# A change to a kernel

A Trainium2 kernel in raw Bass. Each change is traced through the code before it is run; then its result is given, and at the end why.

## The inputs

From the reference program:

~~~python
D_MODEL = 1024
BATCH = 1
SEQ = 256
DEPTH = 2
CHUNK = 64
Q_BLOCK = 128
N_HEADS = 4
HEAD_DIM = 128
BRANCH_W = N_HEADS * HEAD_DIM
RET_DK = HEAD_DIM
RET_DV = HEAD_DIM
GLA_DK = HEAD_DIM // 2
GLA_DV = HEAD_DIM
GLA_LOWRANK = 16
GLA_TAU = 16.0
FOX_D = HEAD_DIM
N_BRANCH = 3
D_FF = 2816
CONV_W = 3
ROPE_BASE = 10000.0
EPS = 1e-6
IN_SPLITS = (
    N_HEADS * RET_DK, N_HEADS * RET_DK, N_HEADS * RET_DV, N_HEADS * RET_DV,
    N_HEADS * GLA_DK, N_HEADS * GLA_DK, N_HEADS * GLA_DV, GLA_LOWRANK, N_HEADS * GLA_DV,
    N_HEADS * FOX_D, N_HEADS * FOX_D, N_HEADS * FOX_D, N_HEADS,
)
IN_W = sum(IN_SPLITS)
F32 = jnp.float32
D_PLE = 256
N_EVEN = (DEPTH + 1) // 2
N_ODD = DEPTH // 2
A_HEADS = 8
A_KV_HEADS = 2
A_GROUP = A_HEADS // A_KV_HEADS
A_HEAD_DIM = 64
A_WIDTH = A_HEADS * A_HEAD_DIM
A_KV_WIDTH = A_KV_HEADS * A_HEAD_DIM
A_WINDOW = 128
A_PREV_CHUNKS = A_WINDOW // CHUNK
B_WIDTH = 512
B_BLOCKS = 8
B_BLOCK = B_WIDTH // B_BLOCKS
B_CONV = 4
RG_C = 8.0
def setup_inputs(seed=0):
    out = dict(first_inputs(seed))
    for name, value in second_inputs(seed + 1).items():
        if name != "x":
            out[name + "_2"] = value
    return out
def setup_inputs(seed=0):
    import zlib
    import numpy as np
    out = dict(_drawn_inputs(seed))
    spreads = {}
    factors = {'norm1_g': 6.695,
     'norm2_g': 7.818,
     'b_gla_a': 8.0,
     'b_fox_f': 8.0,
     'ret_norm_g': 8.0,
     'gla_norm_g': 8.0,
     'q_norm_g': 8.0,
     'k_norm_g': 8.0,
     'b_mg': 8.0,
     'b_conv': 8.0,
     'ple_bg_2': 8.0,
     'a_sinks_2': 8.0,
     'b_conv_b_2': 4.963,
     'b_ba_2': 64.0,
     'b_bx_2': 49.691,
     'c_norm_g_2': 25.766}
    for name, (base, spread) in spreads.items():
        noise = np.random.default_rng([zlib.crc32(name.encode()), seed]).standard_normal(out[name].shape)
        drawn = base * np.exp(spread * noise) if base else spread * noise
        out[name] = jnp.asarray(drawn.astype(out[name].dtype))
    for name, factor in factors.items():
        out[name] = (out[name] * factor).astype(out[name].dtype)
    return out
~~~

## The kernel

This version passes the check below. Parts that the changes do not touch are left out, as marked.

~~~python
import itertools
import math
from contextlib import ExitStack
import numpy as np
import concourse.bass as bass
from concourse import mybir
P = 128
T = 256
D = 1024
KD = D // P
DEPTH = 2
FF = 2816
KF = FF // P
HEADS = 4
CH = 64
# ... lines 16 to 20 left out
A_HEADS = 8
C_HEADS = 8
LEVELS = 7
# ... lines 24 to 99 left out
def vector_columns():
# ... lines 101 to 107 left out
    sizes += [("sinks", A_HEADS), ("b_conv_w", 16), ("b_conv_b", 4), ("b_ba", 4), ("b_bx", 4),
              ("b_lam", 4), ("c_conv_w", 4 * 24), ("c_a_log", 1), ("c_dt", 1), ("c_g", 1)]
# ... lines 110 to 117 left out
TABA = [("bias", A_HEADS * T)]
TABC = [("causal_t", P), ("strict", P), ("level", LEVELS * P), ("sel_c", C_HEADS * P)]
# ... lines 120 to 137 left out
        key = key if isinstance(key, tuple) else (key,)
# ... lines 139 to 144 left out
    def wait_ge(self, *a):
        return self
    def then_inc(self, *a):
        return self
    def matmul(self, *a, **k):
        return self
# ... lines 151 to 197 left out
def weave(main, filler, finished):
    for _ in main:
        finished.add(next(filler, None))
def until(filler, finished, name):
    while name not in finished:
        step = next(filler, "end")
        if step == "end":
            break
        finished.add(step)
def beside(*chains):
    for steps in itertools.zip_longest(*chains):
        yield
def slower(chain, n):
    for i in itertools.count():
        step = next(chain, "end") if i % n == 0 else None
        if step == "end":
# ... lines 214 to 219 stand in the diff
    until(filler, finished, "cv2")
    weave(front(0, "start"), filler, finished)
    weave(front(0, "levels"), slower(filler, 2), finished)
    until(filler, finished, "cv6")
    weave(beside(states(0), front(1, "norm"), ), slower(filler, 4), finished)
# ... lines 225 to 231 stand in the diff
FILL_ONE = [("small", 0, None), ("rk", 0, None), ("rk", 2, "rk"), ("rv", "tokens", "rv"), ("rg", 0, None),
            ("rg", 2, "rg"), ("gq", 0, "gq"), ("gk", 0, "gk"), ("gv", "tokens", "gv"), ("gg", 0, None),
            ("gg", 2, "gg"), ("fq", 0, None), ("fq", 2, "fq"), ("fk", 0, None), ("fk", 2, "fk"),
            ("fv", "tokens", "fv")]
BLOCKS_C = [("cq", 0), ("cq", 2)] + [(name, m0 + m) for name, m0 in (("ck", 0), ("cv", 0), ("cq", 4), ("ck", 4), ("cv", 4),
# ... lines 237 to 244 left out
def build(nc, ins, out_ap, stages):
# ... lines 246 to 298 left out
    with ctx:
# ... lines 300 to 304 left out
        M = Signal(semaphore("products_done"))
        HI = Signal(semaphore("weights_rounded"))
        LO = Signal(semaphore("weights_remaindered"))
        S = Signal(semaphore("scalar_results"))
        V = Signal(semaphore("vector_results"))
# ... lines 310 to 325 left out
        col = sb("col", [P, 64])
# ... lines 327 to 342 left out
        def vcol(name, i=0, n=1, rows=P):
            a, _ = vec_at[name]
            return vec[0:rows, a + i:a + i + n]
        eps_col, ln_eps_col, one_col, ln_eps4_col = (col[:, i:i + 1] for i in range(60, 64))
# ... lines 347 to 356 left out
        norm.y0, norm.rows = ar.get(TT, D), ar.get(2, D)
        norm.diag = norm.rows[:, 1, :].rearrange("p (a b) -> p a b", a=KD)
        norm.grow = norm.rows[:, 0, :]
# ... lines 360 to 384 left out
        one.rows, one.rows2, one.small = ar.get(T), ar.get(T), ar.get(64)
# ... lines 386 to 397 left out
        ab.bias = heads_of(ar.get(widths(TABA)), A_HEADS)
# ... lines 399 to 402 left out
        ab.S, ab.E, ab.small, ab.sc = ar.get(2048), ar.get(2048), ar.get(64), ar.get(8, 384)
        ab.val = heads_of(ab.S[:, 0:1024])
        cc = Views()
        ar = Area(work)
        cc.tab, cc.at = ar.get(widths(TABC)), columns(TABC)
        cc.q, cc.k, cc.v = (ar.get(8, T) for _ in range(3))
        cc.rows, cc.cols = ar.get(4, T), ar.get(TT, 24)
        cc.buf = [ar.get(10 * 512) for _ in range(2)]
        cc.z_part = ar.get(T)
        spare = cc.buf[1]
        cc.pad = [spare[:, i * 518:(i + 1) * 518].rearrange("p (a t) -> p a t", a=2) for i in range(2)]
        cc.con = [spare[:, 1036 + i * 512:1548 + i * 512].rearrange("p (a t) -> p a t", a=2) for i in range(2)]
        cc.ekd, cc.ones = spare[0:8, 2060:2060 + T], spare[0:8, 2060 + T:2060 + T + P]
        cc.beta, cc.gsum, cc.eg, cc.gneg = (cc.rows[0:8, i, :] for i in range(4))
        cc.egc, cc.bec, cc.ekc = ([cc.cols[:, t, 8 * i:8 * i + 8] for t in range(TT)] for i in range(3))
        def CC(name):
            a, w = cc.at[name]
# ... lines 420 to 425 stand in the diff
            v.vt, v.U, v.X, v.Xt, v.T1 = (heads_of(cc.buf[half][:, at + i * 512:at + (i + 1) * 512]) for i in range(5))
            v.kb = v.um0 = v.st = v.X
            v.dec = v.um = v.T1
            v.kt = v.qg = v.U
            v.att = heads_of(cc.v[:, 4 * half + 2 * t:4 * half + 2 * t + 2, :].rearrange("p a t -> p (a t)"))
            v.h0, v.hs, v.tk = 4 * half, slice(4 * half, 4 * half + 4), slice(t * P, (t + 1) * P)
            return v
        chains = {(half, t): chain_views(half, t) for half in range(2) for t in range(TT)}
        cc.sq = [[heads_of(cc.buf[half][:, i * 1024:(i + 1) * 1024]) for i in range(2)] for half in range(2)]
        cc.rs = [cc.buf[half][:, 2048:2048 + T] for half in range(2)]
        HEAD_NORM = {}
# ... lines 437 to 444 left out
        for sec, l, n in (("start", 0, 1), ("wo0", 0, 2), ("down0", 1, 1), ("wo1", 1, 2)):
            gain_of[sec], shift_of[sec] = col[:, 8 * n:8 * n + 8], mods[l][:, 24 * n - 24:24 * n - 16]
# ... lines 447 to 449 left out
        for sec, (l, i) in LN_SITES.items():
            gain_of[sec], shift_of[sec] = vcol(f"ln_g{l}{i}", 0, KD), vcol(f"ln_b{l}{i}", 0, KD)
# ... lines 452 to 458 left out
        def tensor(pe):
            users, seen = [None] * 8, [-1]
            pools, turn = {"all": range(8), "fill": range(3), "chain": range(3, 8), "rows": range(4), "end": range(4, 8)}, {}
            def take(key, signal, *freed, at=None, pool="all"):
                i = pools[pool][turn.get(pool, 0) % len(pools[pool])] if at is None else at
                turn[pool] = turn.get(pool, 0) + (at is None)
                if users[i] is not None:
                    pe.wait_ge(*users[i][0][users[i][1]])
                users[i], bank_of[key] = (signal, freed), i
                return psum[i]
# ... lines 469 to 485 left out
            def project(sec, pair, nk, ms, signal, *freed, operand=None):
                ms = list(ms)
                for i in range(0, len(ms), 2):
                    t = take((sec, ms[i]), signal, *freed, ms[i])
# ... lines 490 to 495 left out
            def project_early(sec, pair, signals, operand):
                ts = [take((sec, 2 * i), *signals[i]) for i in range(2)]
# ... lines 498 to 503 left out
            def project_tokens(sec, pair, n):
                ts = [take((sec, t), S, sec, t) for t in range(TT)]
# ... lines 506 to 527 left out
            def row_steps(sec, pair, nk, operand, pool="all"):
                acc = {(t, n): take(("acc", sec, t, n), V, "x", sec, t, n, pool=pool) for t in range(TT) for n in range(2)}
# ... lines 530 to 560 left out
            def turn_tokens(sec, t, n, banks, src):
                for k in range(4 * n, 4 * n + 4):
                    mm = pe.transpose(halves(banks[k // 2])[:, k % 2, t * P:(t + 1) * P], src[:, t, k * P:(k + 1) * P],
                                      B("ident"))
                    if k % 2:
                        mm.then_inc(*M("turned", sec, t, k // 2))
            def site(sec, between=None):
                plain = sec in ("down1", "pg0")
                banks = [take(("turn", sec, i), V, "h" if plain else "y32", sec, 2 * i + 1) for i in range(4)]
# ... lines 570 to 575 left out
            def gate_rows(sec):
                pe.wait_ge(*V["diag", sec])
                for n in range(2):
                    t = take(("grow", sec, n), S, "grow", sec, n)
                    for j in range(4):
                        mm = pe.matmul(t[:, j * P:(j + 1) * P], B("ones"), norm.diag[:, 4 * n + j, :], start=True,
                                       stop=True)
                    mm.then_inc(*M("grow", sec, n))
            def head_norm(tag, pool="all"):
                x, tmp, rows, sel = HEAD_NORM[tag]
                yield
                t = take(("hn_sum", tag), S, "hn_root", tag, pool=pool)
                pe.wait_ge(*S["hn_sq", tag])
                for h in range(4):
                    mm = pe.matmul(t[0:4, 0:T], B("pick")[:, 8 - h:12 - h], tmp[:, h, :], start=h == 0, stop=h == 3)
                mm.then_inc(*M("hn_sum", tag))
                yield
            def spread(tag, h, pool="all"):
                x, tmp, rows, sel = HEAD_NORM[tag]
                t = take(("hn", tag, h), V, "hn", tag, h, pool=pool)
                pe.wait_ge(*V["hn_rows", tag])
                for j in range(2):
                    mm = pe.matmul(halves(t)[:, j, :], sel[0:4, h + j, :], rows[0:4, 0:T], start=True, stop=True)
                mm.then_inc(*M("hn", tag, h))
            def values(tag, heads, vals, sc, signal, *freed):
                for h in range(heads):
                    if h % 2 == 0:
                        t = take((tag, h), signal, *freed, h)
                    o = halves(t)[:, h % 2, :]
                    pe.matmul(o, vals(h, 0), sc[:, h, 0:T], start=True, stop=False)
                    mm = pe.matmul(o[:, P:T], vals(h, 1), sc[:, h, T:T + P], start=False, stop=True)
                    if h % 2 == 1:
                        mm.then_inc(*M(tag, h - 1))
            def softmax_scores(tag, heads, it, score):
                width, per = P * (it + 1), 4 if it == 0 else 2
                for h0 in range(0, heads, per):
                    t = take((tag, "s", it, h0), V, tag, "s", it, h0)
                    v = t[:, :].rearrange("p (h w) -> p h w", h=per)
                    for h in range(h0, h0 + per):
                        mm = score(h, v[:, h - h0, :], width)
                    mm.then_inc(*M(tag, "s", it, h0))
                    yield
            def softmax_turned(tag, heads, it, E):
# ... lines 619 to 623 left out
                for i in range(0, len(pieces), 4):
                    t = take((tag, "t", it, i), S, tag, "t", it, i)
                    for n, (h, jt) in enumerate(pieces[i:i + 4]):
                        mm = pe.transpose(t[:, n * P:(n + 1) * P], Ev[:, h, jt * P:(jt + 1) * P], B("ident"))
                    mm.then_inc(*M(tag, "t", it, i))
# ... lines 629 to 669 left out
            def gla(l):
                t = take(("gla_z", l), V, "gla_z", l)
                pe.wait_ge(*S[f"small{l}", 0])
                for j in range(2):
                    mm = pe.matmul(halves(t)[:, j, :], one.wa2[32:48, j * P:(j + 1) * P], one.rows[32:48, :],
                                   start=True, stop=True)
                mm.then_inc(*M("gla_z", l))
# ... lines 677 to 679 left out
                for h in range(4):
                    j, lo = h // 2, (h % 2) * 64
                    t = take(("gla_s", l, h), V, "gla_s", l, h)
                    for n in range(4):
                        q = one.gq[lo:lo + 64, j, n * CH:(n + 1) * CH]
                        mm = pe.matmul(t[:, n * CH:(n + 1) * CH], one.kw[n][lo:lo + 64, j, 0:P], q, start=True,
                                       stop=True)
                        if n >= 2:
                            c = T + (n - 2) * CH
                            mm = pe.matmul(t[:, c:c + CH], one.kw[n][lo:lo + 64, j, P:T], q, start=True, stop=True)
                    mm.then_inc(*M("gla_s", l, h))
# ... lines 691 to 700 left out
            def fox(l):
# ... lines 702 to 709 left out
                for it in range(TT):
                    def score(h, o, width, it=it):
                        for c in range(0, width, P):
# ... lines 713 to 716 left out
                            mm = pe.matmul(o[:, w], cum[:, it * P:(it + 1) * P], one.sel[0:4, h, :], start=False,
                                           stop=True)
                        return mm
# ... lines 720 to 729 left out
            def mixer_one(l):
                project_early(f"rq{l}", h_pair, [(S, f"rq{l}", 0), (S, f"rq{l}", 2)], lambda k: V["h", "down0" if l else "start", k])
                finished, filler = set(), filling_one(l)
                until(filler, finished, "rv")
                weave(retention(l), filler, finished)
                until(filler, finished, "gg")
                weave(gla(l), filler, finished)
                until(filler, finished, "all")
                filler = filling_gates(l)
                weave(fox(l), filler, finished)
                until(filler, finished, "all")
# ... lines 741 to 760 left out
            def block(at, freed):
                sec, m = at
                t = take((sec, m), *freed)
# ... lines 764 to 775 left out
            def mixer_ab():
# ... lines 777 to 791 left out
                def recurrence():
# ... lines 793 to 798 left out
                    for w0, name in ((0, "ga"), (4, "gi")):
                        for j in range(0, 4, 2):
                            t = take((name, j), S, name, j)
                            for i in range(2):
                                mm = pe.matmul(halves(t)[:, i, :], ab.wg[:, w0 + j + i, :], ab.cv[:, j + i, :],
                                               start=True, stop=True)
                            mm.then_inc(*M(name, j))
# ... lines 806 to 809 left out
                weave(attention(), filler, finished)
                until(filler, finished, "all")
                rows_product("abo", g_pair, KD, lambda k: V["ya", k // 2 * 2] if k < 4 else V["yb", (k - 4) // 2 * 2])
                site("abo")
            def mixer_c():
                def filling():
                    for i, (name, m) in enumerate(BLOCKS_C):
                        if i < 2:
                            continue
                        t = take((name, m), S, "c_z" if name == "cz" else "c_pad", name, m, pool="fill")
# ... lines 820 to 831 left out
                def decays():
                    yield
                    yield
                    t = take("c_cols", S, "c_cols", pool="chain")
                    pe.wait_ge(*S["c_ekd"])
                    for i in range(TT):
                        for n, src in enumerate((cc.eg, cc.beta, cc.ekd)):
                            c = 24 * i + 8 * n
                            mm = pe.transpose(t[:, c:c + 8], src[:, i * P:(i + 1) * P], B("ident")[0:8, 0:8])
                    mm.then_inc(*M("c_cols"))
                    pe.wait_ge(s_tab, TABLES["c"])
                    yield
                def four(key, fn, *freed, pool="chain"):
                    t = take(key, *freed, pool=pool)
                    for j in range(4):
                        mm = fn(j, t[:, j * P:(j + 1) * P])
                    mm.then_inc(*M(*key))
                def mm_of(lhsT, rhs):
                    return lambda j, o: pe.matmul(o, lhsT(j), rhs(j), start=True, stop=True)
                def turn_of(src):
                    return lambda j, o: pe.transpose(o, src(j), B("ident"))
                def front(half, part_of):
                    h0 = 4 * half
                    if part_of == "norm":
                        yield
                        t = take(("qk_sum", half), S, "qk_root", half, pool="chain")
                        for i, name in enumerate(("cq", "ck")):
                            pe.wait_ge(*S["qk_sq", half, name])
                            for h in range(4):
                                r = 4 * i + h
                                mm = pe.matmul(t[0:8, 0:T], B("pick")[:, 8 - r:16 - r], cc.sq[half][i][:, h, :],
                                               start=r == 0, stop=r == 7)
                        mm.then_inc(*M("qk_sum", half))
                        yield
                        pe.wait_ge(*V["qk_rows", half])
                        for i, name in enumerate(("cq", "ck")):
                            for j in range(0, 4, 2):
                                t = take(("qk", half, name, j), V, "qk", half, name, j, pool="chain")
                                for n in range(2):
                                    mm = pe.matmul(halves(t)[:, n, :], cc.sel[0:8, 4 * i + j + n, :], cc.rs[half][0:8, :],
                                                   start=True, stop=True)
                                mm.then_inc(*M("qk", half, name, j))
                        yield
                    elif part_of == "start":
                        for t in range(TT):
                            c, v = (half, t), chains[half, t]
                            pe.wait_ge(*S["c_conv", "cv", h0 + 2])
                            four(("c_vt", c), turn_of(lambda j: cc.v[:, h0 + j, v.tk]), S, "c_vt", c)
                            four(("c_kb", c), mm_of(lambda j: cc.sel[0:8, h0 + j, :], lambda j: cc.beta[:, v.tk]), V, "c_kb", c)
# ... lines 881 to 884 left out
                            four(("c_diff", c), diff, V, "c_dec", c)
                            yield
                        for t in range(TT):
                            c, v = (half, t), chains[half, t]
                            pe.wait_ge(*V["c_kb", c])
                            four(("c_att", c), mm_of(lambda j: cc.k[:, h0 + j, v.tk], lambda j: cc.q[:, h0 + j, v.tk]),
                                 V, "c_att", c)
                            four(("c_u", c), mm_of(lambda j: cc.k[:, h0 + j, v.tk], lambda j: v.kb[:, j, :]), V, "c_u", c)
                            yield
                    else:
                        for t in range(TT):
                            c, v = (half, t), chains[half, t]
                            pe.wait_ge(*V["c_xt", c, 0])
                            four(("c_X", c), turn_of(lambda j: v.Xt[:, j, :]), S, "c_X", c)
                        yield
                        for n in range(1, LEVELS):
                            for t in range(TT):
                                c, v = (half, t), chains[half, t]
                                pe.wait_ge(*V["c_um", c, n])
                                if n == 1:
                                    pe.wait_ge(*S["c_X", c])
                                four(("c_T", c, n), mm_of(lambda j: v.um[:, j, :], lambda j: v.X[:, j, :]), S, "c_T", c, n)
                            yield
                            for t in range(TT):
# ... lines 909 to 919 stand in the diff
                    c, d = (half, 0), (half, 1)
                    pe.wait_ge(*V["c_xt", c, LEVELS - 1])
                    four(("c_n", c), mm_of(lambda j: v.Xt[:, j, :], lambda j: v.vt[:, j, :]), S, "c_n", c)
                    four(("c_kt", half), turn_of(lambda j: cc.k[:, h0 + j, v.tk]), S, "c_kt", half)
                    four(("c_qg", half), mm_of(lambda j: cc.sel[0:8, h0 + j, :], lambda j: cc.eg[:, w.tk]), V, "c_qg", half)
                    yield
                    pe.wait_ge(*S["c_kt", half])
                    four(("c_st", half), mm_of(lambda j: v.kt[:, j, :], lambda j: v.vt[:, j, :]), S, "c_st", half)
                    pe.wait_ge(*S["c_n", c])
                    four(("c_o", c), mm_of(lambda j: v.T1[:, j, :], lambda j: v.att[:, j, :]), S, "c_o", c)
                    yield
                    pe.wait_ge(*S["c_st", half])
                    four(("c_ks", half), mm_of(lambda j: cc.k[:, h0 + j, w.tk], lambda j: v.st[:, j, :]), V, "c_ks", half)
                    yield
                    pe.wait_ge(*V["c_v", half])
                    four(("c_n", d), mm_of(lambda j: w.Xt[:, j, :], lambda j: w.vt[:, j, :]), S, "c_n", d)
                    yield
                    pe.wait_ge(*S["c_n", d])
                    def both(j, o):
                        pe.matmul(o, v.st[:, j, :], w.qg[:, j, :], start=True, stop=False)
                        return pe.matmul(o, w.T1[:, j, :], w.att[:, j, :], start=False, stop=True)
                    four(("c_o", d), both, S, "c_o", d)
                    yield
                def out(half):
                    pool = "end" if half else "chain"
# ... lines 945 to 951 stand in the diff
                    pass
                site("cwo")
            def p_projection(l):
                g = [group_at(f"pp{l}", k) for k in range(2)]
                pe.wait_ge(*V["h", "p", l])
                pe.wait_ge(*LO[g[1]])
                seen[0] = g[1]
                for t in range(TT):
                    for n in range(2):
                        out = take(("pp", l, t, n), S, "pv", l, t, n, at=bank_of["acc", f"f2d{l}", t, n])
# ... lines 962 to 974 left out
            def per_layer(l):
# ... lines 976 to 978 left out
                for t in range(TT):
                    for n in range(2):
                        acc[t, n] = take(("acc", sec, t, n), S, "sg", sec, t, n)
# ... lines 982 to 1024 left out
        def scalar(act):
            cut, before = [0], []
            def go(out, in_, f, *key, bias=0.0, scale=1.0):
                act.wait_ge(*S.newest())
                act.activation(out, in_, f, bias=bias, scale=scale).then_inc(*S(*key))
# ... lines 1030 to 1039 left out
            def whole(key):
                return psum[bank_of[key]][:, :]
# ... lines 1042 to 1052 left out
            def tokens_out(sec, out, n):
                for t in range(TT):
                    act.wait_ge(*W[sec, t])
                    go(out[:, t, 0:n], whole((sec, t))[:, 0:n], ACT.Copy, sec, t)
            def evacuate(sec, m):
# ... lines 1058 to 1065 left out
                elif name == "small":
                    act.wait_ge(*W[sec, m])
                    go(one.rows[0:48, :], whole((sec, m))[0:48, 0:T], ACT.Copy, sec, m)
                elif name == "mg":
# ... lines 1070 to 1072 left out
                    for j in range(2):
                        go(one.gates[:, m + j, :], halves((sec, m))[:, j, :], ACT.Sigmoid, sec, m,
                           bias=vcol(f"b_mg{l}", m + j))
# ... lines 1076 to 1087 left out
                elif sec == "cab":
                    act.wait_ge(*W[sec, m])
                    go(cc.rows[0:8, 0, :], whole((sec, m))[0:8, 0:T], ACT.Sigmoid)
                    go(cc.rows[0:8, 1, :], whole((sec, m))[32:40, 0:T], ACT.Copy, sec)
                    S.also(sec, m)
            def begin_c(i):
# ... lines 1094 to 1101 left out
                for j in range(2):
                    go(cn[:, j, :], pd[:, j, 3:T + 3], ACT.Identity, "c_con", sec, m,
                       scale=vcol("c_conv_w", 72 + ("cq", "ck", "cv").index(sec) * 8 + m + j))
# ... lines 1105 to 1116 left out
            def site(sec, nk, between=None):
# ... lines 1118 to 1120 left out
                if sec in eps_of:
                    for t in range(TT):
                        act.wait_ge(*V["spread", sec, t])
                        go(norm.std[t], norm.square[t] if sec not in LN_SITES else norm.mean_var[t][:, 1:2], ACT.Sqrt,
                           "std", sec, t, bias=eps_of[sec])
                        act.wait_ge(*V["root", sec, t])
                        for n in range(2):
                            go(norm.y0[:, t, n * 512:(n + 1) * 512], x_tok[:, t, n * 512:(n + 1) * 512], ACT.Identity,
                               "y0", sec, t, n, bias=norm.shift[t] if sec in LN_SITES else 0.0, scale=norm.root[t])
# ... lines 1130 to 1140 left out
            def gate_rows(sec):
                for n in range(2):
                    act.wait_ge(*M["grow", sec, n])
                    go(norm.grow[:, n * 512:(n + 1) * 512], whole(("grow", sec, n)), ACT.Copy, "grow", sec, n)
            def head_norm(tag, eps=EPS, scale=1.0):
                x, tmp, rows, sel = HEAD_NORM[tag]
# ... lines 1147 to 1149 left out
                go(rows[0:4, 0:T], whole(("hn_sum", tag))[0:4, 0:T], ACT.Sqrt, "hn_root", tag,
                   bias=eps_col[0:4, :], scale=scale)
# ... lines 1152 to 1202 left out
            def gla(l):
# ... lines 1204 to 1208 left out
                go(t3, t3, ACT.Ln, "gla_ln", l, bias=one_col)
                for j in range(2):
                    act.wait_ge(*V["gla_d", l, j])
                    c4 = one.t_a[:, 512 + j * T:512 + (j + 1) * T].rearrange("p (n i) -> p n i", n=4)
                    go(ends[:, j, :].unsqueeze(2), c4[:, :, CH - 1:CH], ACT.Exp)
                go(t3, t3, ACT.Exp, "gla_e", l)
# ... lines 1215 to 1225 left out
            def fox(l):
# ... lines 1227 to 1229 left out
                go(t1, t1, ACT.Ln, "fox_ln", l, bias=one_col[0:4, :])
# ... lines 1231 to 1248 left out
            def mixer_one(l):
                come(f"rq{l}", 0, 2)
                finished, filler = set(), filling_one(l)
                until(filler, finished, "rv")
                settle()
                weave(retention(l), filler, finished)
                until(filler, finished, "gg")
                settle()
                weave(gla(l), filler, finished)
                until(filler, finished, "all")
                settle()
                filler = filling_gates(l)
                weave(fox(l), filler, finished)
                until(filler, finished, "all")
# ... lines 1263 to 1271 left out
            def conv_ffn(l):
                for n, (u, g) in enumerate(conv_blocks(l)):
# ... lines 1274 to 1279 left out
                    for j in range(2):
                        f = 2 * n + j
                        go(cv[:, j, :], halves(u)[:, j, :], ACT.Identity, "conv", l, n,
                           bias=vcol(f"b_conv{l}", f), scale=vcol(f"w_conv{l}", 2 * KF + f))
# ... lines 1284 to 1303 left out
            def mixer_ab():
# ... lines 1305 to 1319 left out
                def recurrence():
# ... lines 1321 to 1325 left out
                    for name, dst, bias in (("ga", ab.ga, "b_ba"), ("gi", ab.gi, "b_bx")):
                        for j in range(0, 4, 2):
                            act.wait_ge(*M[name, j])
                            for i in range(2):
                                go(dst[:, j + i, :], halves((name, j))[:, i, :], ACT.Sigmoid, name, j,
                                   bias=vcol(bias, j + i))
                        yield
                    y = col[:, 24:28]
                    go(y, vcol("b_lam", 0, 4), ACT.Abs)
                    go(y, y, ACT.Exp, "ab_lam", scale=-1.0)
# ... lines 1336 to 1338 left out
                    go(ab.ga, ab.ga, ACT.Exp, "ab_a", scale=-1.0)
# ... lines 1340 to 1346 left out
                weave(attention(), filler, finished)
                until(filler, finished, "all")
# ... lines 1349 to 1351 left out
            def mixer_c():
# ... lines 1353 to 1368 left out
                    yield
                round_weights(limit(end_of["cq", 0] - 2))
                round_weights(limit(end_of["cab", 0] - 2))
                begin_c(0)
                evacuate("cab", 0)
                finished, filler = set(), filling()
# ... lines 1375 to 1383 stand in the diff
                    act.wait_ge(*V["c_ekd"])
                    go(cc.ekd, cc.ekd, ACT.Exp, "c_ekd")
                    yield
                    act.wait_ge(*M["c_cols"])
                    go(cc.cols, whole("c_cols")[:, 0:48].rearrange("p (a w) -> p a w", a=TT), ACT.Copy, "c_cols")
                    yield
                def front(half, part_of):
                    h0 = 4 * half
                    if part_of == "norm":
# ... lines 1393 to 1396 left out
                        go(cc.rs[half][0:8, :], whole(("qk_sum", half))[0:8, 0:T], ACT.Sqrt, "qk_root", half,
                           bias=eps_col[0:8, :], scale=float(P))
                        yield
                        yield
                    elif part_of == "start":
                        for t in range(TT):
# ... lines 1403 to 1405 left out
                            for j in range(4):
                                go(v.vt[:, j, :], heads_of(whole(("c_vt", c)))[:, j, :], ACT.Copy, "c_vt", c,
                                   scale=cc.bec[t][:, h0 + j:h0 + j + 1])
                            act.wait_ge(*V["c_dec", c])
                            go(v.dec, v.dec, ACT.Exp, "c_dexp", c)
# ... lines 1411 to 1413 left out
                    else:
                        for t in range(TT):
                            c, v = (half, t), chains[half, t]
                            act.wait_ge(*M["c_X", c])
                            go(v.X, heads_of(whole(("c_X", c))), ACT.Copy, "c_X", c)
                        yield
                        for n in range(1, LEVELS):
                            for t in range(TT):
                                c, v = (half, t), chains[half, t]
                                act.wait_ge(*M["c_T", c, n])
                                go(v.T1, heads_of(whole(("c_T", c, n))), ACT.Copy, "c_T", c, n)
                            yield
                            yield
                def states(half):
                    h0, (v, w) = 4 * half, (chains[half, t] for t in range(TT))
                    c, d = (half, 0), (half, 1)
                    act.wait_ge(*M["c_n", c])
                    for j in range(4):
                        go(v.vt[:, j, :], heads_of(whole(("c_n", c)))[:, j, :], ACT.Copy, scale=cc.ekc[0][:, h0 + j:h0 + j + 1])
                    act.wait_ge(*M["c_kt", half])
                    act.wait_ge(*V["c_xt", c, LEVELS - 1])
                    go(v.kt, heads_of(whole(("c_kt", half))), ACT.Copy, "c_kt", half)
                    go(v.T1, heads_of(whole(("c_n", c))), ACT.Copy, "c_n", c)
                    yield
                    act.wait_ge(*M["c_st", half])
                    go(v.st, heads_of(whole(("c_st", half))), ACT.Copy, "c_st", half)
                    act.wait_ge(*M["c_o", c])
                    go(cc.q[:, v.hs, v.tk], heads_of(whole(("c_o", c))), ACT.Copy, "c_o", c)
                    yield
                    yield
                    act.wait_ge(*M["c_n", d])
                    go(w.T1, heads_of(whole(("c_n", d))), ACT.Copy, "c_n", d)
                    yield
                    act.wait_ge(*V["c_qg", half])
                    act.wait_ge(*M["c_o", d])
                    go(cc.q[:, w.hs, w.tk], heads_of(whole(("c_o", d))), ACT.Copy, "c_o", d)
                    yield
                def out(half):
                    yield from head_norm(("co", half), scale=1.0)
# ... lines 1453 to 1459 stand in the diff
            def p_split(l):
                act.wait_ge(s_p, 32 * l + 16)
                act.wait_ge(*W[ffn_blocks(2, l)[-1][1]])
                go(h_hi[:, 0:2, :], ple.pt, ACT.Copy, "hi", "p", l)
            def p_out(l, i):
                t, n = divmod(i, 2)
                act.wait_ge(*W["pp", l, t, n])
                go(ple.pv[:, t, n * 512:(n + 1) * 512], whole(("pp", l, t, n)), ACT.Copy, "pv", l, t, n)
            def per_layer(l):
                sec = f"pg{l}"
                round_weights(limit(group_at(f"pp{l}", 1)))
                for t in range(TT):
                    for n in range(2):
# ... lines 1473 to 1475 left out
                        go(ple.sg[:, n, :], whole(("acc", sec, t, n)), ACT.Sigmoid, "sg", sec, t, n)
# ... lines 1477 to 1501 left out
        def vector(dve):
            cut, before = [0], []
            def tt(out, a, b, op, *key):
                dve.wait_ge(*V.newest())
                dve.tensor_tensor(out, a, b, op).then_inc(*V(*key))
# ... lines 1507 to 1515 left out
            def reduced(out, a, op, *key):
                dve.wait_ge(*V.newest())
                dve.tensor_reduce(out, a, AX.X, op).then_inc(*V(*key))
# ... lines 1519 to 1528 left out
            def remainder(out, value, hi, *key):
                tt(out, value, hi.bitcast(F32), ALU.subtract, *key)
            def cut_weights(upto):
                while cut[0] < len(loads) and group_of.get(cut[0], -1) <= upto:
# ... lines 1533 to 1535 left out
                    else:
                        n = group_of[s]
                        dve.wait_ge(*HI[n])
                        dve.tensor_tensor(cut_lo[slot_of[n]], raw[s % RAW_SLOTS][:, :, :],
                                          cut_hi[slot_of[n]].bitcast(F32), ALU.subtract).then_inc(*LO(n))
# ... lines 1541 to 1550 left out
            def modulated(l, first, n):
                mod = mods[l]
                dve.wait_ge(*ADA_DONE[l, first + n - 1])
                tt(mod[:, first:first + n], mod[:, first:first + n], vcol(f"b_ada{l}", first, n), ALU.add)
                if first == 0:
                    stt(col[:, 8:16], mod[:, 8:16], 1.0, vcol(f"norm1_g{l}", 0, KD), ALU.add, ALU.mult, "mod", "down0" if l else "start")
                else:
                    stt(col[:, 16:24], mod[:, 32:40], 1.0, vcol(f"norm2_g{l}", 0, KD), ALU.add, ALU.mult, "mod", f"wo{l}")
            def halves(key):
                return psum[bank_of[key]][:, :].rearrange("p (a t) -> p a t", a=2)
            def whole(key):
                return psum[bank_of[key]][:, :]
# ... lines 1563 to 1570 left out
            def evacuate(sec, m):
                name, l = (sec[:-1], int(sec[-1])) if sec[-1] in "01" else (sec, 0)
                if sec == "cab":
                    dve.wait_ge(*S["cab"])
                    ts(cc.gsum, cc.gsum, vcol("c_dt", rows=8), ALU.add, "c_rows")
            def begin_c(i):
# ... lines 1577 to 1583 left out
                for j in range(2):
                    for t in range(2, -1, -1):
                        stt(cn[:, j, :], pd[:, j, t:t + T], vcol("c_conv_w", 24 * t + 8 * part_of + m + j),
# ... lines 1587 to 1605 left out
            def site(sec, nk):
                if nk:
                    cut_weights(limit(group_at(sec, nk - ahead_of[sec] - 1)))
                for t in range(TT):
                    for n in range(2):
                        part_x = x_tok[:, t, n * 512:(n + 1) * 512]
                        if nk:
                            bank = whole(("acc", sec, t, n))
# ... lines 1614 to 1631 left out
                if sec in LN_SITES:
                    dve.wait_ge(s_rows, ROWS[sec])
                    for t in range(TT):
                        tt(x_tok[:, t, :], norm.y0[:, t, :], norm.rows[:, 0, :], ALU.mult)
                        tt(x_tok[:, t, :], x_tok[:, t, :], norm.rows[:, 1, :], ALU.add, "normed", sec)
# ... lines 1637 to 1657 left out
            def head_norm(tag):
                x, tmp, rows, sel = HEAD_NORM[tag]
# ... lines 1660 to 1830 left out
            def conv_ffn(l):
# ... lines 1832 to 1834 left out
                for n, (u, g) in enumerate(blocks):
# ... lines 1836 to 1838 left out
                    for j in range(2):
                        f = 2 * n + j
                        stt(cv[:, j, :], pd[:, j, 1:T + 1], vcol(f"w_conv{l}", KF + f), cv[:, j, :], ALU.mult, ALU.add)
                        stt(cv[:, j, :], pd[:, j, 0:T], vcol(f"w_conv{l}", f), cv[:, j, :], ALU.mult, ALU.add,
# ... lines 1843 to 1866 left out
            def mixer_ab():
# ... lines 1868 to 1873 left out
                def attention():
                    for it in range(TT):
                        yield from softmax("ab", 8, it, lambda h0, per, w: ab.bias[:, h0:h0 + per, T - w:T], 64 ** -0.5,
                                           ab.S, ab.E, ab.small, vcol("sinks", 0, 8))
# ... lines 1878 to 1881 left out
                def recurrence():
# ... lines 1883 to 1889 left out
                    for j in range(4):
                        ts(cv[:, j, :], ab.pad[:, j, 0:T], vcol("b_conv_w", j), ALU.mult, s2=vcol("b_conv_b", j),
                           op1=ALU.add)
                        for t in range(1, 4):
                            stt(cv[:, j, :], ab.pad[:, j, t:t + T], vcol("b_conv_w", 4 * t + j), cv[:, j, :],
# ... lines 1895 to 1897 left out
                    y, s_, s2, acc = (col[:, 24 + 4 * i:28 + 4 * i] for i in range(4))
# ... lines 1899 to 1908 left out
                    ts(y, vcol("b_lam", 0, 4), -1.0, ALU.mult, s2=0.0, op1=ALU.max)
# ... lines 1910 to 1930 left out
                weave(attention(), filler, finished)
                until(filler, finished, "all")
                site("abo", KD)
            def mixer_c():
# ... lines 1935 to 1958 left out
                def decays():
                    g_, t1 = cc.eg, cc.gneg
                    yield
                    ts(t1, cc.gsum, 0.0, ALU.max)
                    dve.wait_ge(*S["c_a"])
                    tt(g_, g_, t1, ALU.add)
                    ts(g_, g_, col[0:8, 40:41], ALU.mult, s2=-1.0, op1=ALU.mult)
# ... lines 1966 to 1970 left out
                    for t in range(TT):
                        tk = slice(t * P, (t + 1) * P)
                        ts(cc.ekd[:, tk], cc.gsum[:, tk], cc.gsum[:, (t + 1) * P - 1:(t + 1) * P], ALU.subtract, "c_ekd",
# ... lines 1974 to 1979 left out
                def front(half, part_of):
                    h0 = 4 * half
                    hs = slice(h0, h0 + 4)
                    def four(*key):
                        dve.wait_ge(*M[key])
                        return heads_of(whole(key))
# ... lines 1986 to 1996 left out
                    elif part_of == "start":
                        for t in range(TT):
                            c, v = (half, t), chains[half, t]
                            tt(v.kb, cc.k[:, hs, v.tk], four("c_kb", c), ALU.mult, "c_kb", c)
                            tt(v.dec, four("c_diff", c), bc(CC("causal_t"), 4), ALU.add, "c_dec", c)
                            yield
                        for t in range(TT):
                            c, v = (half, t), chains[half, t]
                            dve.wait_ge(*S["c_dexp", c])
                            tt(v.att, four("c_att", c), v.dec, ALU.mult, "c_att", c)
                            tt(v.U, four("c_u", c), v.dec, ALU.mult, "c_u", c)
                            tt(v.um0, v.U, bc(cc.levels[:, 0, :], 4), ALU.mult)
                            tt(v.Xt, bc(B("ident"), 4), v.um0, ALU.subtract, "c_xt", c, 0)
                            tt(v.um, v.U, bc(cc.levels[:, 1, :], 4), ALU.mult, "c_um", c, 1)
                            yield
                    else:
                        yield
                        for n in range(1, LEVELS):
# ... lines 2015 to 2025 stand in the diff
                    hs = w.hs
                    def four(*key):
                        dve.wait_ge(*M[key])
                        return heads_of(whole(key))
                    tt(w.qg, cc.q[:, hs, w.tk], four("c_qg", half), ALU.mult, "c_qg", half)
                    yield
                    yield
                    tt(w.T1, four("c_ks", half), bl(cc.egb[:, hs], P), ALU.mult, "c_ks", half)
                    tt(w.vt, w.vt, w.T1, ALU.subtract, "c_v", half)
                    yield
                    yield
                    yield
                def out(half):
                    h0 = 4 * half
                    yield from head_norm(("co", half))
                    for j in range(0, 4, 2):
                        o, z = two_of(cc.q, h0 + j), cc.sq[half][0][:, j:j + 2, :]
                        hi, lo = (g[:, 8 + h0 + j:10 + h0 + j, :].bitcast(F32) for g in (g_hi, g_lo))
                        dve.wait_ge(*M["hn", ("co", half), j])
                        stt(o, o, vcol("c_g"), halves(("hn", ("co", half), j)), ALU.mult, ALU.mult,
                            "hn", ("co", half), j)
                        tt(z, hi, lo, ALU.add)
# ... lines 2048 to 2054 stand in the diff
                dve.wait_ge(*S["hi", "p", l])
                remainder(h_lo[:, 0:2, :], ple.pt, h_hi[:, 0:2, :], "h", "p", l)
            def per_layer(l):
                sec = f"pg{l}"
                cut_weights(limit(group_at(f"pp{l}", 1)))
                for t in range(TT):
# ... lines 2061 to 2068 left out
            for c, value in ((eps_col, EPS), (ln_eps_col, LN_EPS), (one_col, 1.0), (ln_eps4_col, 4 * LN_EPS)):
# ... lines 2070 to 2091 left out
        def gpsimd(pool):
# ... lines 2093 to 2095 left out
            for at in range(n_stages):
# ... lines 2097 to 2101 left out
                elif at in (4, 7):
                    pool.wait_ge(*V["h", "pg0" if at == 7 else "down1", KD - 1])
                    pool.dma_start(norm.rows, ins["ln_rows"][at // 7 * 3]).then_inc(s_rows, 16)
                elif at == 5:
                    pool.wait_ge(*V["h", "f1d0", KD - 1])
                    pool.dma_start(ab.bias, heads_of(ins["taba"], A_HEADS)).then_inc(s_tab, 16)
                    pool.dma_start(ab.wg, ins["rgw"]).then_inc(s_tab, 16)
                    pool.wait_ge(*V["ya", 2])
                    pool.dma_start(norm.rows, ins["ln_rows"][1]).then_inc(s_rows, 16)
                elif at == 8:
# ... lines 2112 to 2114 left out
                    pool.dma_start(norm.rows, ins["ln_rows"][4]).then_inc(s_rows, 16)
                elif at in (6, 9):
# ... lines 2117 to 2119 left out
                    pool.dma_start(norm.rows, ins["ln_rows"][3 * l + 2]).then_inc(s_rows, 16)
# ... lines 2121 to 2153 left out
def pack_vectors(i):
# ... lines 2155 to 2174 left out
    for name, src in (("b_conv_w", "b_conv_w_2"), ("b_conv_b", "b_conv_b_2"), ("b_ba", "b_ba_2"),
                      ("b_bx", "b_bx_2"), ("b_lam", "b_lam_2"), ("c_conv_w", "c_conv_w_2"),
                      ("c_a_log", "c_a_log_2"), ("c_dt", "c_dt_bias_2"), ("c_g", "c_norm_g_2")):
        put(name, i[src][0])
    return out
def matrices(i):
# ... lines 2181 to 2183 left out
    def beside(a, b):
        return np.concatenate([a[:, :2 * P], b[:, :2 * P]], 1)
    for l in range(DEPTH):
# ... lines 2187 to 2199 left out
        out[f"up_first{l}"] = beside(i["w_up"][l], i["w_up"][l][:, FF:])
        for f in (1, 2):
            out[f"f{f}g{l}"], out[f"f{f}u{l}"], out[f"f{f}d{l}"] = (
                i[f"ffn{f}_wg_2"][l], i[f"ffn{f}_wu_2"][l], i[f"ffn{f}_wd_2"][l])
            out[f"f{f}_first{l}"] = beside(i[f"ffn{f}_wg_2"][l], i[f"ffn{f}_wu_2"][l])
# ... lines 2205 to 2233 left out
def tables():
# ... lines 2235 to 2247 left out
        key, qs = jt * P + i[:, None], t[None, jt * P:]
# ... lines 2249 to 2260 left out
    bias = np.zeros((P, A_HEADS, T))
# ... lines 2262 to 2282 left out
    both = np.stack([np.asarray(i["ln_g_2"]), np.asarray(i["ln_b_2"])], 2).astype(np.float32)
# ... lines 2284 to 2313 left out
~~~

## The check

Each version is built for the chip and then run in the instruction-level simulator with its race detector on. The run must end, and the outputs must be finite and agree with the reference within bounds. A version can fail by a data race, a semaphore race, a deadlock, NaN or inf, wrong values, a read of memory that it has not written, or a refusal by the build. The simulator fills memory that was never written with NaN and refuses most reads of bytes that still belong to an earlier tile.

## Change 1, to the kernel above

~~~diff
--- before.py
+++ after.py
@@ -214,6 +214,7 @@
             return
         yield step
 def drive_c(decays, front, states, out, rows, filler, finished):
+    until(filler, finished, "cq0")
     weave(decays, filler, finished)
     until(filler, finished, "ck2")
     weave(front(0, "norm"), filler, finished)
@@ -225,7 +226,7 @@
     weave(front(1, "start"), slower(filler, 4), finished)
     weave(front(1, "levels"), slower(filler, 4), finished)
     until(filler, finished, "cz2")
-    weave(beside(out(0), states(1)), filler, finished)
+    weave(beside(states(1), out(0)), filler, finished)
     until(filler, finished, "all")
     weave(out(1), rows, finished)
     until(rows, finished, "all")
@@ -420,6 +421,8 @@
             return cc.tab[:, a:a + w]
         cc.sel, cc.levels = heads_of(CC("sel_c"), 8), heads_of(CC("level"), LEVELS)
         cc.egb = col[:, 44:52]
+        def halves_of(x, n, second):
+            return x.rearrange("p h (b a s) -> p h b a s", a=2, s=2 ** n)[:, :, :, second, :]
         def chain_views(half, t):
             v = Views()
             at = 2560 * t
@@ -909,11 +912,19 @@
                                 c, v = (half, t), chains[half, t]
                                 pe.wait_ge(*S["c_T", c, n])
                                 pe.wait_ge(*V["c_xt", c, n - 1])
+                                def packed(key, freed):
+                                    return take((key, c, n), V, freed, c, n, pool="chain")[:, 0:T].rearrange(
+                                        "p (h b s) -> p h b s", h=4, s=2 ** n)
+                                T1, Xt = halves_of(v.T1, n, 0), halves_of(v.Xt, n, 1)
                                 if n < LEVELS - 1:
-                                    four(("c_P", c, n), mm_of(lambda j: v.Xt[:, j, :], lambda j: v.T1[:, j, :]),
-                                         V, "c_Xn", c, n)
-                                four(("c_Q", c, n), mm_of(lambda j: v.T1[:, j, :], lambda j: v.Xt[:, j, :]),
-                                     V, "c_xt", c, n)
+                                    p_ = packed("c_P", "c_Xn")
+                                    for j in range(4):
+                                        mm = pe.matmul(p_[:, j, :, :], v.Xt[:, j, :], T1[:, j, :, :], start=True, stop=True)
+                                    mm.then_inc(*M("c_P", c, n))
+                                q_ = packed("c_Q", "c_xt")
+                                for j in range(4):
+                                    mm = pe.matmul(q_[:, j, :, :], v.T1[:, j, :], Xt[:, j, :, :], start=True, stop=True)
+                                mm.then_inc(*M("c_Q", c, n))
                             yield
                 def states(half):
                     h0, (v, w) = 4 * half, (chains[half, t] for t in range(TT))
@@ -945,7 +956,7 @@
                     yield from head_norm(("co", half), pool)
                     for j in range(0, 4, 2):
                         spread(("co", half), j, pool)
-                    yield
+                        yield
                 rows = row_steps("cwo", g_pair, KD, lambda k: V["c_out", k // 2 * 2], pool="rows")
                 drive_c(decays(), front, states, out, itertools.islice(rows, KD - ahead_of["cwo"]), filler, finished)
                 for _ in rows:
@@ -1375,9 +1386,9 @@
                 def decays():
                     act.wait_ge(*V["c_rows"])
                     go(cc.eg, cc.gsum, ACT.Abs)
+                    go(col[0:8, 40:41], vcol("c_a_log", rows=8), ACT.Exp)
                     go(cc.eg, cc.eg, ACT.Exp, scale=-1.0)
-                    go(cc.eg, cc.eg, ACT.Ln, bias=one_col[0:8, :])
-                    go(col[0:8, 40:41], vcol("c_a_log", rows=8), ACT.Exp, "c_a")
+                    go(cc.eg, cc.eg, ACT.Ln, "c_a", bias=one_col[0:8, :])
                     yield
                     act.wait_ge(*V["c_gc"])
                     go(cc.eg, cc.gsum, ACT.Exp, "c_eg")
@@ -1453,7 +1464,7 @@
                     for j in range(4 * half, 4 * half + 4, 2):
                         act.wait_ge(*V["c_gated", j])
                         go(g_hi[:, j:j + 2, :], cc.q[:, j:j + 2, :], ACT.Copy, "hi", "co", j)
-                    yield
+                        yield
                 drive_c(decays(), front, states, out, iter([None] * 4), filler, finished)
                 act.wait_ge(*V["c_out", 6])
                 site("cwo", KD)
@@ -2015,11 +2026,16 @@
                             yield
                             for t in range(TT):
                                 c, v = (half, t), chains[half, t]
+                                def packed(key):
+                                    return whole((key, c, n))[:, 0:T].rearrange("p (h b s) -> p h b s", h=4, s=2 ** n)
+                                X, Xt = halves_of(v.X, n, 0), halves_of(v.Xt, n, 1)
                                 if n < LEVELS - 1:
-                                    tt(v.X, v.X, four("c_P", c, n), ALU.subtract, "c_Xn", c, n)
-                                    dve.wait_ge(*M["c_Q", c, n])
+                                    dve.wait_ge(*M["c_P", c, n])
+                                    tt(X, X, packed("c_P"), ALU.subtract, "c_Xn", c, n)
+                                dve.wait_ge(*M["c_Q", c, n])
+                                if n < LEVELS - 1:
                                     tt(v.um, v.U, bc(cc.levels[:, n + 1, :], 4), ALU.mult, "c_um", c, n + 1)
-                                tt(v.Xt, v.Xt, four("c_Q", c, n), ALU.subtract, "c_xt", c, n)
+                                tt(Xt, Xt, packed("c_Q"), ALU.subtract, "c_xt", c, n)
                             yield
                 def states(half):
                     h0, w = 4 * half, chains[half, 1]
@@ -2048,7 +2064,7 @@
                         tt(o, o, z, ALU.mult, "c_gated", h0 + j)
                         dve.wait_ge(*S["hi", "co", h0 + j])
                         remainder(g_lo[:, h0 + j:h0 + j + 2, :], o, g_hi[:, h0 + j:h0 + j + 2, :], "c_out", h0 + j)
-                    yield
+                        yield
                 drive_c(decays(), front, states, out, iter([None] * 4), filler, finished)
                 site("cwo", KD)
             def p_split(l):
~~~

### Trace

1. Hunks in order.
- `drive_c`: an added `until(filler, finished, "cq0")` before the decays weave, on every engine's stream.
- `drive_c`: `beside(out(0), states(1))` becomes `beside(states(1), out(0))`; chain-pool banks 3 to 7 rotate differently.
- `halves_of`: a new strided view of a [P, 4, 128] operand.
- Tensor levels: c_P and c_Q become 64 columns per head in PSUM columns 0:256 of a chain bank.
- Tensor `out`: the yield moves inside the j loop.
- Scalar decays: the `c_a` key moves from the a_log Exp to the Ln.
- Scalar `out`: yield inside the loop.
- Vector levels: packed subtraction on half of X and half of Xt, with separate waits.
- Vector `out`: yield inside the loop.

2. The `cq0` stop. Does every stream's filler produce that name? Tensor filling has `if i < 2: continue`, which skips the takes for cq0 and cq2; its yields are in the omitted lines 820 to 831. Scalar runs `begin_c(0)` before its filler, so its first filler step may be the one that finishes block 0. If every filler reports completed blocks, this advances each by the same step. If no stream names it, every filler is drained early. If only tensor lacked it, tensor would issue all fill blocks on three banks before `c_cols`, while scalar could sit at `M["c_cols"]`: a possible cycle. The deciding yields are left out. No printed line shows a mismatch, so this stays a risk and not a finding.

3. View shapes. For n=1, s=2, so 128 = b·2·2 gives b=32. One selected half has 32·2 = 64 elements per head. The PSUM view splits 256 as 4·b·2, also b=32. At n=3, s=8 and b=8 on both sides. At n=6, s=64 and b=1 on both sides. Each matmul has a [128,128] stationary operand and 64 moving columns, with 64 output columns. Four heads fill 1024 bytes of a 2048-byte bank. Shapes and bounds close.

4. Are the omitted columns really zero in the update? U comes from k against beta·k times the causal decay, so it is indexed key by query, upper triangular. At level n, um has rows in a=0 and columns in a=1 of each pair, provided the omitted table rows hold the usual level masks. X is block diagonal with blocks of 2^n. T1 = um.T @ X has rows in a=1 and columns in a=0. P = Xt.T @ T1 = X T1 keeps columns a=0. Q = T1.T @ Xt has rows a=0; its columns pass through Xt's diagonal blocks from T1's rows, so they are a=1. Hence `halves_of(v.T1, n, 0)` with X half 0, and `halves_of(v.Xt, n, 1)` with Xt half 1, are the right halves.
First trip n=1: `v.Xt = ident - um0` is block diagonal by 2, and X is its transpose from `c_X`. P touches columns 0,1 of each four and Q touches 2,3. Middle n=3: columns 0 to 7 and 8 to 15 of sixteen. Last n=6: no P; Q updates columns 64 to 127. The results equal the old full updates.

5. PSUM flags. Each of four matmuls has `start=True, stop=True` into disjoint columns. The Trainium skill's page "PSUM — Partial Sum Buffer" says that first_mm clears bits over the bank but not data. No matmul here adds to an earlier one, so values stand. The unused columns 256:512 are not read, since vector reads `[:, 0:T]`. The stepped moving operand is SBUF, with partitions from dim 0 and the later steps inside one row, which is legal.

6. Keys. Tensor calls `take((key, c, n), V, freed, c, n, pool="chain")`, storing key `("c_P", c, n)` and freed key `("c_Xn", c, n)`. Vector reads `whole(("c_P", c, n))` and signals `"c_Xn", c, n`. For Q the pair is `c_Q` and `c_xt`. The increments are `M("c_P", c, n)` and `M("c_Q", c, n)`, and vector waits on both. All agree. At n=6, c_P is neither taken nor waited on. `four` no longer supplies the M wait, and the explicit waits replace it before each PSUM read.

7. Aliases. `v.um = v.T1`: could the next mask overwrite T1 under a matmul? Both P and Q read T1. Vector waits `M["c_Q", c, n]` before `tt(v.um, ...)`; c_Q is incremented by the last of the later matmuls, and "TensorE: Matmul & The Clock Gate" states that matmuls complete in program order. Closed. X is written after M c_P, possibly while Q runs; Q reads T1 and Xt only. The earlier c_T that read X completed before scalar's T1 copy. Xt is written after M c_Q, and both readers are then done. For the next level, tensor waits `c_um` at n+1; the X subtraction precedes it on V. Tensor then waits `c_xt` at n before P and Q. Closed.

8. Vector operands. One input is PSUM fp32, the other SBUF, and the output is SBUF in place. The patterns have three dims after the partition: h, b, s. The skill's scalar-operands page describes the two-tensor layout as three 3-D patterns without saying whether the partition is counted; its SBUF page describes a separate active-channel count beside the element steps. Besides, h step 128 equals b·2^(n+1), so h and b can be folded into one. The output and input cover the same addresses element for element. No illegality is shown.

9. Decays. After the change scalar runs Abs, the a_log Exp into col 40, Exp on eg, then Ln with `"c_a"`. Each `go` waits `S.newest()`. Vector waits `S["c_a"]`, then reads `g_` and `col[0:8, 40:41]`. Both writes precede or are that increment. Vector writes `t1` (gneg), which scalar does not touch here. This closes.

10. `beside(states(1), out(0))`. Would tensor's takes circle? Counting from any slot A: step 1 takes c_n=A, c_kt=B, c_qg=C. Step 2: c_st=D, c_o=E, then hn_sum=A, freed by S c_n, which scalar issues in its first step. Step 3: c_ks=B, freed by S c_kt; first hn spread=C, freed by V c_qg, vector's first act. Step 4: c_n for d=D, freed by S c_st; second spread=E, freed by S c_o. Step 5: c_o for d=A, freed by hn_root. None frees only after its own consumer. The c_v that step 4 needs comes from vector step 3, whose c_ks product was issued ahead of the spread. Scalar's `c_n` for d is in its step 4; a gated wait before it needs the first spread from tensor step 3. The omitted head_norm yields decide exact places, but no printed cycle appears. States(1) uses buf[1] and q heads 4 to 7, while out(0) uses sq[0] in buf[0] and q heads 0 to 3. Disjoint.

11. Yields in `out`. Tensor out has two head_norm yields and now two spread yields, so out(1) lets four row steps go. Row indices 0 to 3 wait `V["c_out", 0]` and `V["c_out", 2]`, both from out(0), so the fourth row step does not wait on out(1). Later rows come after both spreads are issued. Rows use banks 0 to 3 and out(1) uses 4 to 7. For scalar and vector, rows are `iter([None] * 4)`, so extra yields only consume placeholders. In the combined phase tensor still has five steps from states. The S `hi` and V `c_gated` handshakes alternate in the same j order, so this closes.

12. The riskiest changed access is the packed in-place update of X and Xt, closed by step 4's block structure and by `dve.wait_ge(*M["c_Q", c, n])` ahead of the T1 and Xt writes. Left over is the filler's naming of `cq0`, whose lines are omitted; it would show as a deadlock if tensor's stream differs. No definite fault follows from the printed code, so the forecast is a pass.

Verdict before the run: it passes the check (chance of passing: 80 in 100).

### Result

The version passed the check. It also gave the right result on a Trainium2 chip.

## Why change 1 passed

A near version failed with a data race:

~~~text
PsumBankConflict: PSUM bank conflict (core 0): DVE READ(psum3) and the earlier PE WRITE(psum3) both use PSUM bank 3, partitions 0-31, and nothing orders them: the earlier instruction is PE instruction #11922 and engine DVE is only synchronized with PE instructions through #11918.
Prior Instruction I-13308 :  PE Matmult out=[dt.float32@psum3_set+448:[[512, 128], [1, 64]]] in=[dt.float32@work_set+11314:[[19900, 128], [4, 32], [1, 2]], dt.float32@work_set+11824:[[19900, 128], [1, 128]]] start_tensor_calc=True stop_tensor_calc=True tile_size=(128, 128) tile_position=(0, 0)  update:S[products_done]++1
[cut]
~~~

From that version to this one:

~~~diff
--- before.py
+++ after.py
@@ -913,12 +913,14 @@
                                 pe.wait_ge(*S["c_T", c, n])
                                 pe.wait_ge(*V["c_xt", c, n - 1])
-                                t_ = take(("c_PQ", c, n), V, "c_xt", c, n, pool="chain")
-                                p_, q_ = (t_[:, a * T:(a + 1) * T].rearrange("p (h b s) -> p h b s", h=4, s=2 ** n)
-                                          for a in range(2))
+                                def packed(key, freed):
+                                    return take((key, c, n), V, freed, c, n, pool="chain")[:, 0:T].rearrange(
+                                        "p (h b s) -> p h b s", h=4, s=2 ** n)
                                 T1, Xt = halves_of(v.T1, n, 0), halves_of(v.Xt, n, 1)
                                 if n < LEVELS - 1:
+                                    p_ = packed("c_P", "c_Xn")
                                     for j in range(4):
                                         mm = pe.matmul(p_[:, j, :, :], v.Xt[:, j, :], T1[:, j, :, :], start=True, stop=True)
                                     mm.then_inc(*M("c_P", c, n))
+                                q_ = packed("c_Q", "c_xt")
                                 for j in range(4):
                                     mm = pe.matmul(q_[:, j, :, :], v.T1[:, j, :], Xt[:, j, :, :], start=True, stop=True)
@@ -2025,14 +2027,14 @@
                             for t in range(TT):
                                 c, v = (half, t), chains[half, t]
-                                p_, q_ = (whole(("c_PQ", c, n))[:, a * T:(a + 1) * T].rearrange(
-                                    "p (h b s) -> p h b s", h=4, s=2 ** n) for a in range(2))
+                                def packed(key):
+                                    return whole((key, c, n))[:, 0:T].rearrange("p (h b s) -> p h b s", h=4, s=2 ** n)
                                 X, Xt = halves_of(v.X, n, 0), halves_of(v.Xt, n, 1)
                                 if n < LEVELS - 1:
                                     dve.wait_ge(*M["c_P", c, n])
-                                    tt(X, X, p_, ALU.subtract, "c_Xn", c, n)
+                                    tt(X, X, packed("c_P"), ALU.subtract, "c_Xn", c, n)
                                 dve.wait_ge(*M["c_Q", c, n])
                                 if n < LEVELS - 1:
                                     tt(v.um, v.U, bc(cc.levels[:, n + 1, :], 4), ALU.mult, "c_um", c, n + 1)
-                                tt(Xt, Xt, q_, ALU.subtract, "c_xt", c, n)
+                                tt(Xt, Xt, packed("c_Q"), ALU.subtract, "c_xt", c, n)
                             yield
                 def states(half):
~~~

The place where this could most easily break is the vector read of c_P, `tt(X, X, packed("c_P"), ALU.subtract, "c_Xn", c, n)`. It follows only a wait on `M["c_P", c, n]`, while TensorE may still be writing c_Q. What keeps it right is that `packed` calls `take` once for P and once for Q. Two consecutive takes from the chain pool (banks 3 to 7) give different banks. P's bank can be reused only after `c_Xn`, and Q's only after `c_xt`.

The near version took one bank, `c_PQ`, with P in columns 0:256 and Q in 256:512. Its message fits n = 1. The write at offset 448 = 256 + 3·64 is Q's fourth matmul, #11922. DVE is synchronized through #11918, four matmuls earlier, which is likely P's last one, carrying the c_P increment. The DVE read is likely `tt(X, X, p_, ...)`; the message does not print it.

The columns are disjoint, but the rule goes by bank and quadrant. The message states it for bank 3, partitions 0-31, and the PSUM page says the same of the chip, disjoint columns included.

The smaller update itself holds because `halves_of` picks X's half 0 and Xt's half 1, the only columns that P and Q change, provided the unprinted level masks are the usual ones.

The trace in hindsight. The forecast was right, but the trace did not close the main risk. Step 7 saw that X is written "possibly while Q runs" and checked only the SBUF operands; no step asked whether the read of P and the write of Q share a bank. Step 6 listed the two takes without drawing that conclusion. Steps 4 and 7 carried the pass on values and on reuse of T1.



Step 2 rested on unprinted filler yields, step 4 on unprinted level masks, and step 11 on unprinted row steps. The result settles, for this version, the `cq0` doubt, step 8's operand doubt and step 10's question of a cycle.

To carry over. When two PSUM products are packed smaller and one is read before the other finishes, check that they lie in different banks or quadrants, or that the read and the other product's writes are ordered, for example by a read that waits for both; disjoint columns of one bank and quadrant are not enough.
